# Moving the low-half computation of the w_down weights from the Pool engine to the Vector engine

A Trainium2 kernel in raw Bass, reviewed for correctness before it was run.

## The reference

~~~python
import math
import jax, jax.numpy as jnp
from jax import lax
import numpy as np
D_MODEL = 1024
BATCH = 1
SEQ = 1024
DEPTH = 1
DEC_BATCH = 1
DEC_SEQ = 32
PAST_LEN = 128
CHUNK = 64
Q_BLOCK = 128
RET_HEADS = 4
RET_DK = 128
RET_DV = 256
DA_HEADS = 4
DA_DK = 128
DA_DV = 256
D_FF = 2816
CONV_W = 3
PLE_DIM = 256
ROPE_THETA = 10000.0
EPS = 1e-6
RET_QK = RET_HEADS * RET_DK
RET_V = RET_HEADS * RET_DV
DA_QK = DA_HEADS * 2 * DA_DK
DA_V = DA_HEADS * DA_DV
IN_WIDTHS = (RET_QK, RET_QK, RET_V, RET_V, DA_QK, DA_QK, DA_V, D_MODEL, D_MODEL)
D_IN = sum(IN_WIDTHS)
SPLIT_IDX = [int(v) for v in np.cumsum(IN_WIDTHS)[:-1]]
kernel_name = 'hybrid_retention_diffattn_stream_step'
def rms_norm(x, g=None):
    xf = x.astype(jnp.float32)
    y = xf * lax.rsqrt(jnp.mean(xf * xf, axis=-1, keepdims=True) + EPS)
    if g is not None:
        y = y * g.astype(jnp.float32)
    return y.astype(x.dtype)
def rope(x, pos):
    d = x.shape[-1]
    inv = ROPE_THETA ** (-jnp.arange(0, d, 2, dtype=jnp.float32) / d)
    ang = pos.astype(jnp.float32)[:, None] * inv[None, :]
    ang = jnp.concatenate([ang, ang], axis=-1)
    shape = (1, pos.shape[0]) + (1,) * (x.ndim - 3) + (d,)
    cos = jnp.cos(ang).reshape(shape)
    sin = jnp.sin(ang).reshape(shape)
    xf = x.astype(jnp.float32)
    rot = jnp.concatenate([-xf[..., d // 2:], xf[..., :d // 2]], axis=-1)
    return (xf * cos + rot * sin).astype(x.dtype)
def ret_log_gamma():
    return jnp.log(1.0 - jnp.exp2(-5.0 - jnp.arange(RET_HEADS, dtype=jnp.float32)))
def retention_chunk(q, k, v, S, log_g):
    C = q.shape[1]
    idx = jnp.arange(C, dtype=jnp.float32)
    diff = idx[:, None] - idx[None, :]
    decay = jnp.where(diff >= 0, jnp.exp(log_g[:, None, None] * jnp.maximum(diff, 0.0)), 0.0)
    scores = jnp.einsum('bihd,bjhd->bhij', q, k) * decay[None]
    intra = jnp.einsum('bhij,bjhe->bihe', scores, v)
    q_decay = jnp.exp((idx + 1.0)[:, None] * log_g[None, :])
    inter = jnp.einsum('bihd,bhde->bihe', q, S) * q_decay[None, :, :, None]
    k_decay = jnp.exp((C - 1.0 - idx)[:, None] * log_g[None, :])
    S_new = jnp.exp(C * log_g)[None, :, None, None] * S + jnp.einsum('bjhd,bjhe->bhde', k * k_decay[None, :, :, None], v)
    return intra + inter, S_new
def retention_prompt(q, k, v, log_g):
    B, S = q.shape[:2]
    n = S // CHUNK
    def to_chunks(t):
        return t.reshape((B, n, CHUNK) + t.shape[2:]).transpose(1, 0, 2, 3, 4)
    def step(state, xs):
        qc, kc, vc = xs
        o, state = retention_chunk(qc, kc, vc, state, log_g)
        return state, o
    S0 = jnp.zeros((B, RET_HEADS, RET_DK, RET_DV), jnp.float32)
    S_fin, o = lax.scan(step, S0, (to_chunks(q), to_chunks(k), to_chunks(v)))
    o = o.transpose(1, 0, 2, 3, 4).reshape(B, S, RET_HEADS, RET_DV)
    return o, S_fin
def diff_core(q, k, v, mask, lam):
    s = jnp.einsum('bqhmd,bkhmd->bhmqk', q, k, preferred_element_type=jnp.float32) * (DA_DK ** -0.5)
    if mask is not None:
        s = jnp.where(mask, s, jnp.finfo(jnp.float32).min)
    p = jax.nn.softmax(s, axis=-1)
    a = p[:, :, 0] - lam * p[:, :, 1]
    return jnp.einsum('bhqk,bkhe->bqhe', a.astype(v.dtype), v)
def diff_attn_prompt(q, k, v, lam):
    B, S = q.shape[:2]
    nb = S // Q_BLOCK
    qb = q.reshape(B, nb, Q_BLOCK, DA_HEADS, 2, DA_DK).transpose(1, 0, 2, 3, 4, 5)
    k_chunk = jnp.arange(S) // CHUNK
    def one_block(args):
        qi, bi = args
        q_chunk = (bi * Q_BLOCK + jnp.arange(Q_BLOCK)) // CHUNK
        mask = k_chunk[None, :] <= q_chunk[:, None]
        return diff_core(qi, k, v, mask, lam)
    o = lax.map(one_block, (qb, jnp.arange(nb)))
    return o.transpose(1, 0, 2, 3, 4).reshape(B, S, DA_HEADS, DA_DV)
def layer(x, ple, pos, past, lp, layer_idx):
    B, T, _ = x.shape
    h = rms_norm(x, lp['g_mix'])
    z = h @ lp['w_in']
    rq, rk, rv, rg, dq, dk, dv, ga, gb = jnp.split(z, SPLIT_IDX, axis=-1)
    log_g = ret_log_gamma()
    rq = rope(rq.reshape(B, T, RET_HEADS, RET_DK), pos).astype(jnp.float32)
    rk = (rope(rk.reshape(B, T, RET_HEADS, RET_DK), pos) * (RET_DK ** -0.5)).astype(jnp.float32)
    rv = rv.reshape(B, T, RET_HEADS, RET_DV).astype(jnp.float32)
    if past is None:
        o_r, S_new = retention_prompt(rq, rk, rv, log_g)
    else:
        o_r, S_new = retention_chunk(rq, rk, rv, past[2].astype(jnp.float32), log_g)
    o_r = rms_norm(o_r).astype(x.dtype).reshape(B, T, RET_V) * jax.nn.silu(rg)
    branch_a = o_r @ lp['w_ret_br']
    lam_init = 0.8 - 0.6 * math.exp(-0.3 * layer_idx)
    lam = (jnp.exp(jnp.sum(lp['lam_q1'].astype(jnp.float32) * lp['lam_k1'].astype(jnp.float32)))
           - jnp.exp(jnp.sum(lp['lam_q2'].astype(jnp.float32) * lp['lam_k2'].astype(jnp.float32))) + lam_init)
    dq = rope(rms_norm(dq.reshape(B, T, DA_HEADS, 2, DA_DK), lp['g_qn']), pos)
    dk = rope(rms_norm(dk.reshape(B, T, DA_HEADS, 2, DA_DK), lp['g_kn']), pos)
    dv = dv.reshape(B, T, DA_HEADS, DA_DV)
    if past is None:
        o_d = diff_attn_prompt(dq, dk, dv, lam)
    else:
        k_all = jnp.concatenate([past[0].astype(dk.dtype), dk], axis=1)
        v_all = jnp.concatenate([past[1].astype(dv.dtype), dv], axis=1)
        o_d = diff_core(dq, k_all, v_all, None, lam)
    o_d = (rms_norm(o_d, lp['g_dnorm']) * (1.0 - lam_init)).reshape(B, T, DA_V)
    branch_b = o_d @ lp['w_da_br']
    m = jax.nn.sigmoid(ga) * branch_a + jax.nn.sigmoid(gb) * branch_b
    x = x + m @ lp['w_out']
    u = rms_norm(x, lp['g_ffn']) @ lp['w_up']
    buf = jnp.zeros((B, CONV_W - 1, 2 * D_FF), u.dtype) if past is None else past[3].astype(u.dtype)
    u_full = jnp.concatenate([buf, u], axis=1)
    cw = lp['conv_w']
    c = sum(cw[j] * u_full[:, j:j + T] for j in range(CONV_W)) + lp['conv_b']
    cg, cv = jnp.split(c, 2, axis=-1)
    x = x + (jax.nn.silu(cg) * cv) @ lp['w_down']
    conv_new = u_full[:, -(CONV_W - 1):]
    x = x + jax.nn.sigmoid(rms_norm(x, lp['g_ple']) @ lp['w_ple_gate']) * (ple @ lp['w_ple'])
    return x, (dk, dv, S_new, conv_new)
def setup_inputs(seed: int = 0) -> dict:
    key = jax.random.key(seed)
    ks = iter(jax.random.split(key, 32))
    def nrm(shape, scale):
        return jax.random.normal(next(ks), shape, jnp.float32) * scale
    def gain(shape):
        return 1.0 + nrm(shape, 0.02)
    return {
        'x_prompt': nrm((BATCH, SEQ, D_MODEL), 1.0),
        'x_sample': nrm((DEC_BATCH, DEC_SEQ, D_MODEL), 1.0),
        'cache_k': nrm((DEPTH, DEC_BATCH, PAST_LEN, DA_HEADS, 2, DA_DK), 1.0),
        'cache_v': nrm((DEPTH, DEC_BATCH, PAST_LEN, DA_HEADS, DA_DV), 1.0),
        'state_ret': nrm((DEPTH, DEC_BATCH, RET_HEADS, RET_DK, RET_DV), 0.3),
        'state_conv': nrm((DEPTH, DEC_BATCH, CONV_W - 1, 2 * D_FF), 1.0),
        'p_prompt': nrm((DEPTH, BATCH, SEQ, PLE_DIM), 1.0),
        'p_sample': nrm((DEPTH, DEC_BATCH, DEC_SEQ, PLE_DIM), 1.0),
        'g_mix': gain((DEPTH, D_MODEL)),
        'w_in': nrm((DEPTH, D_MODEL, D_IN), D_MODEL ** -0.5),
        'g_qn': gain((DEPTH, DA_DK)),
        'g_kn': gain((DEPTH, DA_DK)),
        'lam_q1': nrm((DEPTH, DA_DK), 0.1),
        'lam_k1': nrm((DEPTH, DA_DK), 0.1),
        'lam_q2': nrm((DEPTH, DA_DK), 0.1),
        'lam_k2': nrm((DEPTH, DA_DK), 0.1),
        'g_dnorm': gain((DEPTH, DA_DV)),
        'w_ret_br': nrm((DEPTH, RET_V, D_MODEL), RET_V ** -0.5),
        'w_da_br': nrm((DEPTH, DA_V, D_MODEL), DA_V ** -0.5),
        'w_out': nrm((DEPTH, D_MODEL, D_MODEL), D_MODEL ** -0.5),
        'g_ffn': gain((DEPTH, D_MODEL)),
        'w_up': nrm((DEPTH, D_MODEL, 2 * D_FF), D_MODEL ** -0.5),
        'conv_w': nrm((DEPTH, CONV_W, 2 * D_FF), CONV_W ** -0.5),
        'conv_b': nrm((DEPTH, 2 * D_FF), 0.02),
        'w_down': nrm((DEPTH, D_FF, D_MODEL), D_FF ** -0.5),
        'g_ple': gain((DEPTH, D_MODEL)),
        'w_ple_gate': nrm((DEPTH, D_MODEL, D_MODEL), D_MODEL ** -0.5),
        'w_ple': nrm((DEPTH, PLE_DIM, D_MODEL), PLE_DIM ** -0.5),
    }
def reference(x_prompt, x_sample, cache_k, cache_v, state_ret, state_conv, p_prompt, p_sample,
              g_mix, w_in, g_qn, g_kn, lam_q1, lam_k1, lam_q2, lam_k2, g_dnorm, w_ret_br, w_da_br,
              w_out, g_ffn, w_up, conv_w, conv_b, w_down, g_ple, w_ple_gate, w_ple):
    pos_p = jnp.arange(x_prompt.shape[1])
    pos_s = PAST_LEN + jnp.arange(x_sample.shape[1])
    yp, ys = x_prompt, x_sample
    kp, ks_, vp, vs, rp, rs, cp, cs = [], [], [], [], [], [], [], []
    for i in range(DEPTH):
        lp = dict(g_mix=g_mix[i], w_in=w_in[i], g_qn=g_qn[i], g_kn=g_kn[i], lam_q1=lam_q1[i],
                  lam_k1=lam_k1[i], lam_q2=lam_q2[i], lam_k2=lam_k2[i], g_dnorm=g_dnorm[i],
                  w_ret_br=w_ret_br[i], w_da_br=w_da_br[i], w_out=w_out[i], g_ffn=g_ffn[i],
                  w_up=w_up[i], conv_w=conv_w[i], conv_b=conv_b[i], w_down=w_down[i],
                  g_ple=g_ple[i], w_ple_gate=w_ple_gate[i], w_ple=w_ple[i])
        yp, (k1, v1, s1, c1) = layer(yp, p_prompt[i], pos_p, None, lp, i)
        ys, (k2, v2, s2, c2) = layer(ys, p_sample[i], pos_s,
                                     (cache_k[i], cache_v[i], state_ret[i], state_conv[i]), lp, i)
        kp.append(k1); ks_.append(k2); vp.append(v1); vs.append(v2)
        rp.append(s1); rs.append(s2); cp.append(c1); cs.append(c2)
    return (yp, ys, jnp.stack(kp), jnp.stack(ks_), jnp.stack(vp), jnp.stack(vs),
            jnp.stack(rp), jnp.stack(rs), jnp.stack(cp), jnp.stack(cs))
_drawn_inputs = setup_inputs
def setup_inputs(seed=0):
    import zlib
    import numpy as np
    out = dict(_drawn_inputs(seed))
    spreads = {}
    factors = {'g_qn': 6.474, 'g_dnorm': 6.877, 'g_ffn': 2.92, 'conv_b': 4.584, 'g_ple': 8.0}
    for name, (base, spread) in spreads.items():
        noise = np.random.default_rng([zlib.crc32(name.encode()), seed]).standard_normal(out[name].shape)
        drawn = base * np.exp(spread * noise) if base else spread * noise
        out[name] = __import__('jax').numpy.asarray(drawn.astype(out[name].dtype))
    for name, factor in factors.items():
        out[name] = (out[name] * factor).astype(out[name].dtype)
    return out
~~~

## The kernel before

This version passed the check below.

Parts that the change does not touch are left out, as marked.

~~~python
import math
from contextlib import ExitStack
import concourse.bass as bass
from concourse import mybir
F32 = mybir.dt.float32
F32R = mybir.dt.float32r
ALU = mybir.AluOpType
ACT = mybir.ActivationFunctionType
AX_X = mybir.AxisListType.X
P = 128
D = 1024
KT = D // P
NP = 1024
NS = 32
NT = NP + NS
PAST = 128
TILES = NP // P + 1
LAST = TILES - 1
THIRD = NT // 3
HEADS = 4
DK, DV = 128, 256
FF = 2816
FT = FF // P
GAP = 2
UW = NT + 2 * GAP
CW = UW - GAP
EPS = 1e-6
LAM_INIT = 0.8 - 0.6 * math.exp(-0.3 * 0)
MASKED = -1e30
SLOTS = 8
RAW = 4
C_RQ, C_RK, C_RV, C_RG, C_DQ, C_DK, C_DV, C_GA = 0, 512, 1024, 2048, 3072, 4096, 5120, 6144
GATES = 24
FIRST = 15
U_RET = FIRST
U_DIFF = U_RET + 4 * HEADS
U_BRIDGE = U_DIFF + 3
U_B = U_DIFF + 1 + 8 * HEADS
U_UP = U_B + 24
PLAIN = 2
BILINEAR = FT - PLAIN
U_DOWN = U_UP + 2 * PLAIN
U_PLE = U_DOWN + 3 * 24
A_DIFF = FIRST + 1
A_UP = A_DIFF
A_PLE = A_UP + 2 * PLAIN
RET_TILES = HEADS * TILES
PERIOD = TILES + 3
DIFF_STEPS = (HEADS - 1) * PERIOD + TILES + 5
EARLY = 3
PA_SLOT, PB_SLOT = 0, 4
BRIDGE_SLOT = 3
DIFF_GATE_SLOTS = (3, 7)
GATE_BANKS = (3, 2, 0, 1, 3, 2)
L_B1 = TILES
L_B2 = L_B1
L_FFN = L_B2 + 48
H_DOWN = L_FFN + 24
H_PLE = H_DOWN + 3 * FT
# ... lines 60 to 67 left out
L_DOWN = L_FFN + 24
L_PLE = L_DOWN + 3 * FT
PG_SLOTS = (4, 5, 2)
PLE_SLOTS = (3, 8)
DOWN_SLOTS = (4, 5, 6, 0, 7, 1, 2, 3)
HALF = NT // 2
QUARTER = HALF // 2
KH = KT // 2
RAW_HALVES = 6
NEEDS = {"P1": ("V1", "Y11"), "P2": ("V2", "Y21"), "P3": ("S4", "Y22"), "P4": ("G2", "T4"),
         "P5": ("S1", "T1"), "P6": ("S2", "T2"), "P7": ("S3", "T3")}
ORDER = ("P1", "P6", "P7", "P4", "P5", "P2", "P3")
SUMS = ("U1", "U2", "G first", "V kept", "G second", "V first", "V second")
RAW_ORDER = ("V1", "G1", "G2", "V2")
ROUNDED = ("V1", "G2", "V2", "S2", "S3", "S1", "S4")
PREPARED = ("-V1", "S1", "S2", "S3", "S4", "-S2", "-S3", "-G2", "-S1", "-V2", "-S4")
DOWN_SHARED = (0, 1, 2, 3, 4, 5)
HID_GROUPS = (0, 3, 7, 11, 16, FT - 1, FT)
CHUNKS, RING = 36, 6
GATE_PIECES = 4
SQ_DOWN, SSQ_DOWN = 24, 21
HC = 2 * P + 4
# ... lines 90 to 101 left out
def kernel_program(nc, t):
    with ExitStack() as ctx:
        def sb(name, shape, dt=F32):
            return ctx.enter_context(nc.sbuf_tensor(name, shape, dt))
        def sem(name):
            return ctx.enter_context(nc.semaphore(name))
        def dram(name, shape):
            return nc.dram_tensor(name, shape, F32, kind="Internal").ap()
# ... lines 110 to 142 left out
        ps = ctx.enter_context(nc.psum_tensor("ps", [P, 8, 512], F32))
# ... lines 144 to 170 left out
        def acc(n):
            b = 3 * (n % 2)
            return ps[:, b:b + 3, 0:THIRD]
        def wk(w, slot, k):
            return w[:, slot, k * P:(k + 1) * P]
        xin = scr[:, 0:5 * D].rearrange("p (b n) -> p b n", b=5)
# ... lines 177 to 193 left out
        class Carve:
            def __init__(self, tensor, words):
                self.tensor, self.words, self.at = tensor, words, 0
            def take(self, n):
# ... lines 198 to 268 left out
        S = {n: sem(n) for n in names.split()}
# ... lines 270 to 308 left out
        def lo_half(p, product, tensor=None):
            at = 9 * 8 * P + (7 * (1 - p % 2) + ORDER.index(product)) * KH * P
            return (w_all if tensor is None else tensor)[:, at:at + KH * P]
        def hi_at(s):
            return 0 if s == 7 else 3 * 8 * P if s == 8 else (2 + s) * 8 * P
        def lo_at(s):
            return 8 * P if s == 7 else 15 * 8 * P if s == 8 else (9 + s) * 8 * P
        def down_slot(j):
            return DOWN_SLOTS[j % SLOTS]
        def t1_hi(kk, c):
# ... lines 319 to 375 left out
        def product(m):
            return spare(m % 2)
        def down_words(j):
            return 8 * P if j % 3 < 2 else (FT - 16) * P
        def third_of(v, c):
# ... lines 381 to 411 left out
        def _(sp):
            def load_x(i):
                src = t["x_prompt"][0, i * P:(i + 1) * P, :] if i < LAST else t["x_sample"][0]
                sp.dma_start(x_tile(i), src).then_inc(x_landed[i], 16)
            def weights(before, j, src, wait=True):
                if wait:
                    sp.wait_ge(S["w_split"], before + (j - 3))
                dst = w_raw[:, j % RAW, 0:src.shape[1] * src.shape[2]]
                sp.dma_start(dst.rearrange("p (k c) -> p k c", k=src.shape[1]), src).then_inc(w_landed[j % RAW], 16)
            def first_weights(j):
                weights(0, j, w_in[:, :, C_RG + j * P:C_RG + (j + 1) * P], wait=False)
# ... lines 423 to 441 left out
            def gate_column(n):
                return C_RG + n * P if n < 8 else C_GA + (n - 8) * P
            for j in range(RAW, FIRST):
                weights(0, j, w_in[:, :, gate_column(j):gate_column(j) + P])
            for h in range(HEADS):
# ... lines 447 to 457 left out
            for b, name in enumerate(("w_ret_br", "w_da_br", "w_out")):
                with sp.Fori(0, 2) as g:
                    for j in range(4):
                        weights(g * 4 + (U_B + 8 * b), j, w_of[name][:, :, bass.ds(g * (4 * P) + j * P, P)])
# ... lines 462 to 467 left out
            def load_half(p, name):
                n = RAW_ORDER.index(name)
                q, c, k0 = 4 * p + n, (0 if name[0] == "G" else FF) + (PLAIN + p) * P, KH * (name[1] == "2")
                if q < RAW_HALVES:
                    sp.wait_ge(S["w_split"], U_UP + q // 2 + 1)
                    sp.wait_ge(S["piece_free"], 2 * (CHUNKS - RING + q + 1))
                elif n < 2:
# ... lines 475 to 482 left out
            def x_back(c):
                sp.dma_start(full[:, :].rearrange("p (k n) -> p k n", k=KT)[:, :, c * THIRD:(c + 1) * THIRD],
                             x2_d[:, :, c * THIRD:(c + 1) * THIRD].rearrange("k p n -> p k n")
                             ).then_inc(S[later["x_back" if c else "x_first_back"][0]], 16)
            def down_weights(before, j, at):
                k = 8 * (j % 3)
                weights(before, j, w_of["w_down"][:, k:min(k + 8, FT), bass.ds(at + (j // 3) * P, P)])
            last = BILINEAR - 1
            done(sp, "w_prepared", prepared(last, "-S4"))
            for j in range(3):
                down_weights(U_DOWN, j, 0)
            done(sp, "product_done", products_done(last, "P6"))
            for j in range(3, 7):
                down_weights(U_DOWN, j, 0)
            done(sp, "product_done", products_done(last, "P3"))
            for g in range(3, 5):
                sp.wait_ge(S["hid_st"], 32 * hid_group(g)[1])
                load_hidden(sp, g, 0)
            for j in range(7, 10):
                down_weights(U_DOWN, j, 0)
            x_back(0)
            for j in range(10, 12):
                down_weights(U_DOWN, j, 0)
            x_back(1)
            x_back(2)
            for j in range(12):
                down_weights(U_DOWN + 12, j, 4 * P)
            with sp.Fori(1, 3) as third:
                with sp.Fori(0, 2) as g:
                    for j in range(12):
                        down_weights(third * 24 + g * 12 + U_DOWN, j, g * (4 * P))
            for m in range(2):
                weights(U_PLE, m, w_of["w_ple_gate"][:, :, m * P:(m + 1) * P])
# ... lines 516 to 522 left out
        def _(pool):
            def split(before, j, slot, words=8 * P, others=0):
                landed = (before + (j - j % RAW)) * 4 + 16
                pool.wait_ge(w_landed[j % RAW], landed)
                pool.sem_inc(S["w_begun"], 1)
                raw = w_raw[:, j % RAW, 0:words]
                if before + j < U_DOWN:
                    hi, lo = w_hi[:, slot, 0:words], w_lo[:, slot, 0:words]
                else:
                    hi, lo = w_all[:, hi_at(slot):hi_at(slot) + words], w_all[:, lo_at(slot):lo_at(slot) + words]
                pool.tensor_scalar(hi, raw, 1.0, 0.0, ALU.mult, ALU.add).then_inc(S["w_hi_done"], 1)
                pool.wait_ge(S["w_hi_done"], before + (j + 1 - others))
                pool.tensor_tensor(lo, raw, hi.bitcast(F32), ALU.subtract).then_inc(S["w_split"], 1)
            for j in range(8):
                if j:
# ... lines 538 to 557 left out
                    pool.wait_ge(S["ret_proj"], (HEADS - 1) * TILES)
                for j in range(3):
                    split(0, unit + j, PA_SLOT + j)
                if h == 0:
                    split(0, U_BRIDGE, BRIDGE_SLOT)
                    unit += 1
                if h:
                    pool.wait_ge(S["pb_done"], h * TILES)
                else:
                    pool.wait_ge(S["ret_proj"], HEADS * TILES)
                for j in range(3):
                    split(0, unit + 3 + j, PB_SLOT + j)
                for j in range(2):
                    if h:
                        wait_piece(pool, h - 1, 4 + j, S["gate_part"])
                    else:
                        pool.wait_ge(S["acc_done"], A_DIFF)
                    split(0, unit + 6 + j, DIFF_GATE_SLOTS[j])
            for j in range(8):
                if j == 0:
                    pool.wait_ge(S["pa_done"], HEADS * TILES)
                    pool.wait_ge(S["a_done"], HEADS * TILES - 1)
                if j in DIFF_GATE_SLOTS:
                    wait_piece(pool, HEADS - 1, 4 + (j == DIFF_GATE_SLOTS[1]), S["gate_part"])
                if j == PB_SLOT:
                    pool.wait_ge(S["pb_done"], HEADS * TILES)
                split(U_B, j, j)
            for b in range(1, 3):
                for j in range(8):
                    pool.wait_ge(S["piece_done"], 24 * b - 8 + j + 1)
                    split(0, U_B + 8 * b + j, j)
            for j in range(4):
                pool.wait_ge(S["piece_done"], 64 + j + 1)
                split(U_UP, j, j)
            final = BILINEAR - 1
            for j in range(8):
                if j in DOWN_SHARED:
                    done(pool, "w_prepared", shared_done(j, 11))
                    pool.wait_ge(S["w_split"], U_DOWN + j)
                    pool.sem_inc(S["w_split"], 1)
                    continue
                done(pool, "product_done", products_done(final, {6: "P2", 7: "P3"}[j]))
                if j == 6:
                    pool.wait_ge(S["lo_done"], L_DOWN + FT - 1)
                split(U_DOWN, j, down_slot(j), words=down_words(j), others=len(DOWN_SHARED) if j > 5 else 0)
            def down_lo(before, j):
                slot, words = down_slot(j), down_words(j)
                pool.wait_ge(S["down_hi"], before + (j - 7))
                pool.tensor_tensor(w_all[:, lo_at(slot):lo_at(slot) + words], w_raw[:, j % RAW, 0:words],
                                   w_all[:, hi_at(slot):hi_at(slot) + words].bitcast(F32),
                                   ALU.subtract).then_inc(S["w_split"], 1)
            for j in range(8, 24):
                down_lo(0, j)
            with pool.Fori(1, 3) as third:
                for j in range(24):
                    down_lo(third * 24, j)
            for m in range(2):
                pool.wait_ge(S["down_done"], 22 + m)
                split(U_PLE, m, PG_SLOTS[m], others=64 + len(DOWN_SHARED))
            pool.wait_ge(S["lo_done"], L_PLE + 3 * KT)
            pool.wait_ge(S["down_done"], 24)
            for j in range(2):
                split(U_PLE, 2 + j, PLE_SLOTS[j], others=64 + len(DOWN_SHARED))
            for m in range(2, 8):
                if m > 2:
                    pool.wait_ge(S["acc_done"], gate_done(m - 3))
                split(U_PLE, gate_unit(m), PG_SLOTS[m % 3], others=64 + len(DOWN_SHARED))
        @block.tensor
        def _(pe):
            def three(out, lhs, rhs, start, stop):
                pe.matmul(out, lhs[0], rhs[0], start=start, stop=False)
                pe.matmul(out, lhs[0], rhs[1], start=False, stop=False)
                return pe.matmul(out, lhs[1], rhs[0], start=False, stop=stop)
            def bank_piece(n, slot, k, c):
                at = slice(k * NT + c * THIRD, k * NT + (c + 1) * THIRD)
                return three(acc(n)[:, c, :], (wk(w_hi, slot, k), wk(w_lo, slot, k)),
                             (a_hi[:, at], a_lo[:, at]), k == 0, k == KT - 1)
            def feature_tile(n, slot, release=False):
                for k in range(KT):
                    for c in range(3):
                        last = bank_piece(n, slot, k, c)
                    if release and k < KT - 1:
                        last.then_inc(S["a_used"], 1)
                return last
            def up_pair(sums):
                for c in range(3):
                    for m in range(2):
                        if c == 0:
                            pe.wait_ge(S["w_split"], U_UP + m + 1)
                        pe.wait_ge(S["piece_free"], 67 + c + 3 * m)
                        for k in range(KT):
                            if m == 0:
                                pe.wait_ge(S["lo_done"], L_FFN + c * KT + k + 1)
                            last = bank_piece(m, m, k, c)
                        if c == 2:
                            last.then_inc(S["acc_done"], 1)
                        if c == 0 and m == 0:
                            sums()
            def x_transposes(i):
                r, src = rows(i), x_tile(i)
                pe.wait_ge(x_landed[i], 16)
# ... lines 659 to 673 left out
            def first_gate(n, c, k0=0, k1=KT):
                if c == 0 and k0 == 0:
                    pe.wait_ge(S["w_split"], n + 1)
                pe.wait_ge(S["lo_done"], 3 * (c + 1))
                if n == 1 and c:
# ... lines 679 to 696 left out
            half = KT // 2
            pe.wait_ge(S["w_split"], 1)
            pe.wait_ge(S["hi_done"], 3)
            first_passes(0, ((w_hi, a_hi), (w_lo, a_hi)), k1=half)
# ... lines 701 to 713 left out
            def gate_tile(j):
                pe.wait_ge(S["w_split"], j + 1)
                pe.wait_ge(S["acc_free"], j - 1)
                feature_tile(j, j % SLOTS).then_inc(S["acc_done"], 1)
# ... lines 718 to 733 left out
            for j in range(5, FIRST - 1):
                gate_tile(j)
            def gate_third(bank, slot, c, k0=0, k1=KT):
                for k in range(k0, k1):
                    at = slice(k * NT + c * THIRD, k * NT + (c + 1) * THIRD)
                    last = three(ps[:, bank, 0:THIRD], (wk(w_hi, slot, k), wk(w_lo, slot, k)),
                                 (a_hi[:, at], a_lo[:, at]), k == 0, k == KT - 1)
                return last
# ... lines 742 to 756 left out
            j = FIRST - 1
            pe.wait_ge(S["w_split"], j + 1)
            pe.wait_ge(S["acc_free"], j - 1)
            for c in range(3):
                gate_third(c, j % SLOTS, c).then_inc(S["acc_done" if c == 2 else "gate_part"], 1)
            for s in range(RET_TILES + 4):
                n = s
                if n < RET_TILES:
                    h, i = divmod(n, TILES)
                    if i == 0:
                        pe.wait_ge(S["w_split"], U_RET + 4 * h + 4)
                    if n >= 3:
                        pe.wait_ge(S["rope_done"], 2 * (n - 2))
# ... lines 770 to 777 left out
                if 0 <= c < 3:
                    if c == 0:
                        pe.wait_ge(S["w_split"], U_BRIDGE + 1)
                    pe.wait_ge(S["v_done"], RET_TILES - 2 + c)
                    pe.wait_ge(S["rope_done"], 2 * (RET_TILES - 2 + c))
# ... lines 783 to 823 left out
                if n == RET_TILES - 1:
                    pe.wait_ge(S["w_split"], U_DIFF + 3)
                    pe.wait_ge(S["gate_ev"], GATE_PIECES - 1)
                    project(0, 0, PA_SLOT, PA_SLOT + 3, k1=EARLY)
# ... lines 828 to 836 left out
            def gate_half(h, k0):
                if k0 == 0:
                    pe.wait_ge(S["w_split"], 8 * h + (U_DIFF + 8))
                    pe.wait_ge(S["d_rope"], 2 * (h * TILES + TILES - 1))
                    pe.wait_ge(S["d_v"], h * TILES + TILES - 1)
                return gate_third(GATE_BANKS[0], DIFF_GATE_SLOTS[0], 0, k0, k0 + KT // 2)
            def gate_fill(h, n):
                if n < 2:
                    pe.wait_ge(S["w_split"], 8 * h + (U_DIFF + 8 + n))
                if n < 2:
                    pe.wait_ge(S["d_rope"], 2 * (h * TILES + TILES - 1))
# ... lines 848 to 898 left out
            def branch_piece(p):
                b, c, m = p // 24, p // 8 % 3, p % 8
                if c == 0:
                    pe.wait_ge(S["w_split"], U_B + 8 * b + m + 1)
                bank_clear(p)
                if m == 0 and b == 0:
# ... lines 905 to 916 left out
            for s in range(DIFF_STEPS):
                now, turned, scored, weighed, normed = (tile_at(s, lag) for lag in range(5))
                fill = fill_at(s, 0)
                if now and now[2]:
                    h, i, n = now
                    if i == 0:
                        pe.wait_ge(S["w_split"], 8 * h + (U_DIFF + 4))
                        wait_piece(pe, h - 1, 2, S["gate_ev"])
                    if i == 1:
# ... lines 926 to 987 left out
                if now:
                    h, i, n = now
                    if i == 0:
                        pe.wait_ge(S["w_split"], 8 * h + (U_DIFF + 7))
                        if h:
                            wait_piece(pe, h - 1, 3, S["gate_ev"])
# ... lines 994 to 1030 left out
            for half in range(2):
                pe.wait_ge(S["w_split"], U_UP + 2 + half + 1)
                pe.wait_ge(S["acc_free"], A_UP + half + 1)
                feature_tile(half, 2 + half).then_inc(S["acc_done"], 1)
# ... lines 1035 to 1079 left out
            with pe.Fori(0, 3) as third:
                pe.wait_ge(S["down_free"], third * 8 + 2)
                for k in range(FT):
                    if k % 8 == 0:
                        pe.wait_ge(S["w_split"], third * 24 + (U_DOWN + 3 + k // 8 + 1))
                    pe.wait_ge(S["lo_done"], third * FT + (L_DOWN + k + 1))
                    for m in range(2):
# ... lines 1087 to 1090 left out
                for m in range(2, 8):
                    pe.wait_ge(S["down_free"], third * 8 + (m + 1))
                    for k in range(FT):
                        if k % 8 == 0:
                            pe.wait_ge(S["w_split"], third * 24 + (U_DOWN + 3 * m + k // 8 + 1))
                        last = down_piece(m, k)
                        if m == 7 and k < FT - 1:
# ... lines 1098 to 1121 left out
            def gate_piece3(m, c, k0=0, k1=KT):
                if c == 0:
                    pe.wait_ge(S["w_split"], U_PLE + gate_unit(m) + 1)
                for k in range(k0, k1):
                    if m == 0:
# ... lines 1127 to 1183 left out
            gate_piece3(1, 2, k0=4).then_inc(S["acc_done"], 1)
            pe.wait_ge(S["w_split"], U_PLE + 4)
            pe.wait_ge(S["ple_lo"], 5)
            ple_product(0)
# ... lines 1188 to 1201 left out
        def _(act):
# ... lines 1203 to 1631 left out
            def t_rounded(name):
                done(act, "t_sum", 3 if name == "T2" else 1 if name == "T1" else 2 if name == "T3" else 4)
                if name == "T2":
                    act.wait_ge(S["w_split"], U_UP + 4)
                    act.wait_ge(S["acc_done"], A_UP + 2)
                    out = t_left[:, 0:KH * HALF].rearrange("p (k n) -> p k n", k=KH)
# ... lines 1638 to 1652 left out
            def shared_hi(j):
                if j < 3:
                    done(act, "product_done", products_done(BILINEAR - 2, "P3"))
                else:
                    done(act, "product_done", products_done(BILINEAR - 1, {3: "P6", 4: "P5", 5: "P4"}[j]))
                act.wait_ge(w_landed[j % RAW], (U_DOWN + j - j % RAW) * 4 + 16)
                at, words = hi_at(down_slot(j)), down_words(j)
                signal(act.activation(w_all[:, at:at + words], w_raw[:, j % RAW, 0:words], ACT.Copy), "w_rounded")
# ... lines 1661 to 1719 left out
            def square_of_third(third, m):
# ... lines 1721 to 1724 left out
                act.activation(row(1, THIRD) if m else row(0)[:, cut], x(m)[:, cut],
                               ACT.Square).then_inc(S["sq_done"], 1)
            def weights_hi(third, m, following):
                for j in range(3 * m + 8, 3 * m + 11):
                    if j < 24 or following:
                        slot, words = down_slot(j), down_words(j)
                        act.wait_ge(S["down_done"], third * 8 + (m + 1))
                        act.wait_ge(w_landed[j % RAW], (third * 24 + (U_DOWN + j - j % RAW)) * 4 + 16)
                        act.activation(w_all[:, hi_at(slot):hi_at(slot) + words], w_raw[:, j % RAW, 0:words],
                                       ACT.Copy).then_inc(S["down_hi"], 1)
            def down_third(third, following):
                for m in range(7):
                    square_of_third(third, m)
# ... lines 1738 to 1812 left out
        def _(dve):
# ... lines 1814 to 1826 left out
            def x_lo_part(i):
                at = slice(i * P, i * P + rows(i))
                dve.wait_ge(S["hi_done"], i + 1)
                dve.tensor_tensor(a_lo_k[:, :, at], a_pre_k[:, :, at], a_hi_k[:, :, at].bitcast(F32),
                                  ALU.subtract).then_inc(S["lo_done"], 1)
            for i in range(3):
                pre(i)
# ... lines 1834 to 1878 left out
            dve.wait_ge(S["lam_e"], 1)
            dve.scalar_tensor_tensor(neg_lam, lamt[:, 7:8], LAM_INIT, lamt[:, 6:7], ALU.subtract, ALU.subtract).then_inc(S["g_scaled"], 1)
            dve.wait_ge(S["head_const"], 4 * 16)
            dve.tensor_scalar(gqk[:, 0, :], gqk[:, 0, :], DK ** -0.5, None, ALU.mult).then_inc(S["g_scaled"], 1)
# ... lines 1883 to 1896 left out
            def operand_lo(t):
                for k in range(KT):
                    dve.wait_ge(S["hi_done"], L_B2 + 8 * t + k + 1)
                    dve.tensor_tensor(third_of(alo(k), t % 3), third_of(apre(k), t % 3),
                                      third_of(ahi(k), t % 3).bitcast(F32), ALU.subtract).then_inc(S["lo_done"], 1)
            def rotate(src, i, b, groups, prods, before_p, done):
                r, ti = rows(i), i if i < LAST else PAST // P
# ... lines 1904 to 1912 left out
                out = qk[0:r, b, 0:groups * P].rearrange("p (g s c) -> p g s c", g=groups, s=2)
                dve.tensor_tensor(out[:, :, 0, :], x4[:, :, 0, :], bb[:, :, 0, :], ALU.subtract).then_inc(done, 1)
                dve.tensor_tensor(out[:, :, 1, :], x4[:, :, 1, :], bb[:, :, 1, :], ALU.add).then_inc(done, 1)
            for s in range(RET_TILES + 5):
                n = s - 5
                if 0 <= n < RET_TILES:
                    r, b = rows(n % TILES), n % 2
                    dve.wait_ge(S["ot_hi"], n + 1)
                    dve.tensor_tensor(o_t[:, b, :, 0:r].bitcast(F32R), o_t[:, b, :, 0:r], o_hi[:, :, 0:r].bitcast(F32),
                                      ALU.subtract).then_inc(S["ot_lo"], 1)
                c = s - RET_TILES - 1
                if 0 <= c < 3:
# ... lines 1925 to 2153 left out
            def normed_lo(c, k):
                dve.wait_ge(S["hi_done"], L_FFN + c * KT + k + 1)
                dve.tensor_tensor(third_of(alo(k), c), third_of(x(k), c),
                                  third_of(ahi(k), c).bitcast(F32), ALU.subtract).then_inc(S["lo_done"], 1)
            def x_lo(t, k):
                dve.wait_ge(S["hi_done"], L_B2 + 8 * t + k + 1)
                dve.tensor_tensor(third_of(alo(k), t % 3), third_of(x(k), t % 3), third_of(ahi(k), t % 3).bitcast(F32),
                                  ALU.subtract).then_inc(S["lo_done"], 1)
            def chunk_scaled(q):
                if q < 24 and is_scaled(q):
# ... lines 2164 to 2219 left out
            def t_sums():
# ... lines 2221 to 2224 left out
                done(dve, "y_norm", 3 * KT)
                signal(dve.tensor_tensor(y["Y11"], y["Y12"], y["Y11"], ALU.subtract), "t_sum")
                signal(dve.tensor_tensor(y["Y12"], y["Y22"], y["Y12"], ALU.subtract), "t_sum")
                done(dve, "t_sum", 1)
                signal(dve.tensor_tensor(y["Y22"], y["Y22"], y["Y11"], ALU.subtract), "t_sum")
                done(dve, "t_sum", 3)
                signal(dve.tensor_tensor(y["Y21"], y["Y21"], y["Y22"], ALU.subtract), "t_sum")
            def t_low(name):
                n = ("T2", "T1", "T3", "T4").index(name)
                done(dve, "t_hi", n + 1)
                if name == "T1":
                    lo, exact = block_of(full_r, 0, 0), block_of(full, 0, 0)
                    for kk, c in ((0, None), (1, 0), (1, 1)):
                        cut = slice(0, HALF) if c is None else slice(c * QUARTER, (c + 1) * QUARTER)
                        hi = t_left[:, KH * HALF:5 * HALF] if c is None else t1_hi(kk, c)
                        dve.tensor_tensor(lo[:, kk, cut], exact[:, kk, cut], hi.bitcast(F32), ALU.subtract)
                    hi = t_row[:, 0:2 * HALF].rearrange("p (k n) -> p k n", k=2)
                    last = dve.tensor_tensor(lo[:, 2:4, :], exact[:, 2:4, :], hi.bitcast(F32), ALU.subtract)
                else:
                    k0, second, hi = {
                        "T2": (KH, 1, t_left[:, 0:KH * HALF].rearrange("p (k n) -> p k n", k=KH)),
                        "T3": (0, 1, block_of(a_hi, 0, 1)), "T4": (KH, 0, block_of(a_lo, 0, 1))}[name]
                    last = dve.tensor_tensor(block_of(full_r, k0, second), block_of(full, k0, second), hi.bitcast(F32), ALU.subtract)
                signal(last, "t_lo")
            def prepare(p, names):
                def product_of(w):
                    return {w0: n for n, (w0, _) in NEEDS.items()}[w]
                for name in names:
                    w = name.strip("-")
                    if name[0] == "-":
# ... lines 2255 to 2259 left out
                        out = dve.tensor_tensor(lo_half(p, product_of(w)), src,
                                                hi_half(p, product_of(w)).bitcast(F32), ALU.subtract)
                    else:
                        out, s1, s2 = (lo_half(p, product_of(x_), w_sum) for x_ in (w, "S1", "S2"))
# ... lines 2264 to 2267 left out
                        elif name == "S2":
                            done(dve, "w_prepared", prepared(p, "S1"))
                            out = dve.tensor_tensor(out, s1, raw_of(p, "V1"), ALU.subtract)
                        elif name == "S3":
                            out = dve.tensor_tensor(out, raw_of(p, "V1"), raw_of(p, "G1"), ALU.subtract)
                        else:
                            half_landed(dve, 4 * p + 3)
                            done(dve, "w_prepared", prepared(p, "S2"))
                            out = dve.tensor_tensor(out, raw_of(p, "V2"), s2, ALU.subtract)
                    signal(out, "w_prepared")
            def add_sum(p, name):
# ... lines 2279 to 2303 left out
            def shared_lo(j):
                slot, words = down_slot(j), down_words(j)
                done(dve, "w_rounded", shared_done(j, 7))
                signal(dve.tensor_tensor(w_all[:, lo_at(slot):lo_at(slot) + words], w_raw[:, j % RAW, 0:words],
                                         w_all[:, hi_at(slot):hi_at(slot) + words].bitcast(F32), ALU.subtract),
                       "w_prepared")
            def lo_of_hidden(g, third):
                for k in range(*hid_group(g)):
                    cut = slice(k * THIRD, (k + 1) * THIRD)
                    dve.wait_ge(S["hi_done"], third * FT + (H_DOWN + k + 1))
                    dve.tensor_tensor(a_lo[:, cut], a_pre[:, cut], a_hi[:, cut].bitcast(F32),
                                      ALU.subtract).then_inc(S["lo_done"], 1)
            t_sums()
            conv(0, 0)
# ... lines 2318 to 2333 left out
                hidden(g - 1)
                add_sum(p, "U1")
                if more:
                    prepare(p + 1, PREPARED[:2])
                else:
                    shared_lo(0)
                    shared_lo(1)
                add_sum(p, "U2")
                if more:
                    prepare(p + 1, PREPARED[2:5])
                else:
                    shared_lo(2)
                    shared_lo(3)
                add_sum(p, "G first")
                if more:
                    prepare(p + 1, PREPARED[5:8])
                add_sum(p, "V kept")
                add_last(p, "G second")
                if more:
                    prepare(p + 1, PREPARED[8:10])
                else:
                    shared_lo(4)
                    lo_of_hidden(0, 0)
                    lo_of_hidden(1, 0)
                    shared_lo(5)
                conv(g, 0)
                add_sum(p, "V first")
            lo_of_hidden(2, 0)
            add_last(BILINEAR - 1, "V second")
            lo_of_hidden(3, 0)
            conv(FT - 1, 1)
            hidden(FT - 1)
            lo_of_hidden(4, 0)
            last_row = slice((FT - 1) * THIRD, FT * THIRD)
            dve.wait_ge(S["hi_done"], H_DOWN + FT)
            dve.tensor_tensor(a_lo[:, last_row], row(2, THIRD), a_hi[:, last_row].bitcast(F32),
                              ALU.subtract).then_inc(S["lo_done"], 1)
            def down_sum(third, m):
                cut = bass.ds(third * THIRD, THIRD)
                if m == 0 and third == 0:
                    done(dve, "x_first_back", 16)
                if m == 0 and third == 1:
                    done(dve, "x_back", 32)
                dve.wait_ge(S["down_done"], third * 8 + (m + 1))
                dve.tensor_tensor(x(m)[:, cut], x(m)[:, cut], ps[:, (m + 6) % 8, 0:THIRD], ALU.add).then_inc(S["down_free"], 1)
            def down_squares(third, m):
                add_squares(row(0)[:, bass.ds(third * THIRD, THIRD)], row(1, THIRD),
                            third * 8 + (SQ_DOWN + m + 1), third * 7 + (SSQ_DOWN + m - 1))
            def down_third(third, following):
                for m in range(7):
                    down_sum(third, m)
                    if m >= 2:
                        down_squares(third, m - 1)
                down_squares(third, 6)
                if following:
                    for g in range(6):
                        lo_of_hidden(g, third + 1)
                    down_sum(third, 7)
                else:
                    for k in range(KT):
                        gated_lo(0, k)
                    down_sum(third, 7)
                    for k in range(KT):
                        gated_lo(1, k)
                down_squares(third, 7)
            def gated_lo(c, k):
                dve.wait_ge(S["hi_done"], H_PLE + c * KT + k + 1)
                dve.scalar_tensor_tensor(part3(a_lo, c, k), third_of(x(k), c), cols[:, 16 + k:17 + k],
                                         part3(a_hi, c, k).bitcast(F32), ALU.mult, ALU.subtract).then_inc(S["lo_done"], 1)
            def ple_lo_part(b):
                dve.wait_ge(S["ple_hi"], b + 1)
                dve.tensor_tensor(ple_part(ple_lo, b), ple_block(b), ple_part(ple_hi, b).bitcast(F32),
                                  ALU.subtract).then_inc(S["ple_lo"], 1)
            for third in range(2):
                down_third(third, True)
            down_third(2, False)
            for k in range(KT):
                gated_lo(2, k)
            for c in range(3):
                dve.wait_ge(S["rms_rt"], 3 + c + 1)
                dve.reciprocal(third_of(row(5), c), third_of(row(5), c)).then_inc(S["rms_inv"], 1)
            for b in range(5):
                ple_lo_part(b)
            dve.wait_ge(S["rms_inv"], 6)
            def gate_scaled(m):
                if m < 2:
                    dve.wait_ge(S["acc_done"], gate_done(m))
                    dve.tensor_tensor(thirds(row(m % 2)), acc(m + 1), thirds(row(5)), ALU.mult).then_inc(S["acc_free"], 1)
                else:
                    dve.wait_ge(S["y_done"], m - 1)
                    for c in range(3):
                        dve.wait_ge(S["acc_done"], gate_done(m) - 2 + c)
                        last = dve.tensor_tensor(third_of(row(m % 2), c), acc(m + 1)[:, c, :], third_of(row(5), c), ALU.mult)
                    last.then_inc(S["acc_free"], 1)
            def gated_sum(m):
                dve.wait_ge(S["sig_done"], m + 1)
                dve.wait_ge(S["acc_done"], ple_done(m))
                dve.tensor_tensor(thirds(row(m % 2)), acc(m + 1), thirds(row(m % 2)), ALU.mult).then_inc(S["y_mul"], 1)
                dve.wait_ge(S["y_mul"], m + 1)
                dve.tensor_tensor(x(m), x(m), row(m % 2), ALU.add).then_inc(S["y_done"], 1)
            gate_scaled(0)
            gate_scaled(1)
            gated_sum(0)
# ... lines 2437 to 2453 left out
INPUTS = ["x_prompt", "x_sample", "cache_k", "cache_v", "state_ret", "state_conv", "p_prompt", "p_sample",
          "g_mix", "w_in", "g_qn", "g_kn", "lam_q1", "lam_k1", "lam_q2", "lam_k2", "g_dnorm", "w_ret_br",
          "w_da_br", "w_out", "g_ffn", "w_up", "conv_w", "conv_b", "w_down", "g_ple", "w_ple_gate", "w_ple"]
OUTPUTS = [("y_prompt", (1, NP, D)), ("y_sample", (1, NS, D)),
# ... lines 2458 to 2461 left out
def shape_constants():
    import numpy as np
    inv = np.float32(10000.0) ** (-np.arange(0, DK, 2, dtype=np.float32) / np.float32(DK))
    ang = np.arange(NP, dtype=np.float32)[:, None] * inv[None, :].astype(np.float32)
# ... lines 2466 to 2482 left out
def kernel(**inputs):
    import numpy as np
    import concourse.bacc as bacc
    from concourse.bass_utils import run_bass_kernel_spmd
    nc = bacc.Bacc("TRN2", target_bir_lowering=False, num_devices=1)
    arrays = {n: np.ascontiguousarray(inputs[n]) for n in INPUTS}
    arrays.update(shape_constants())
    t = {n: nc.dram_tensor(n, a.shape, F32, kind="ExternalInput").ap() for n, a in arrays.items()}
    for n, shape in OUTPUTS:
        t[n] = nc.dram_tensor(n, shape, F32, kind="ExternalOutput").ap()
# ... lines 2493 to 2496 left out
~~~

## The change

The low halves of the `w_down` weights, units 8 to 71, were computed on Pool in one stream of `tensor_tensor` subtracts. The change moves them to the Vector engine, three units after each output tile, matching the order in which `weights_hi` on ACT makes the high halves. Pool is left with the first two unshared down units and then the `w_ple_gate` and `w_ple` splits. The Vector engine now raises `w_split` for these units, after waiting until Pool has signalled the first eight.

~~~diff
--- before.py
+++ after.py
@@ -599,19 +599,8 @@
                 done(pool, "product_done", products_done(final, {6: "P2", 7: "P3"}[j]))
                 if j == 6:
                     pool.wait_ge(S["lo_done"], L_DOWN + FT - 1)
                 split(U_DOWN, j, down_slot(j), words=down_words(j), others=len(DOWN_SHARED) if j > 5 else 0)
-            def down_lo(before, j):
-                slot, words = down_slot(j), down_words(j)
-                pool.wait_ge(S["down_hi"], before + (j - 7))
-                pool.tensor_tensor(w_all[:, lo_at(slot):lo_at(slot) + words], w_raw[:, j % RAW, 0:words],
-                                   w_all[:, hi_at(slot):hi_at(slot) + words].bitcast(F32),
-                                   ALU.subtract).then_inc(S["w_split"], 1)
-            for j in range(8, 24):
-                down_lo(0, j)
-            with pool.Fori(1, 3) as third:
-                for j in range(24):
-                    down_lo(third * 24, j)
             for m in range(2):
                 pool.wait_ge(S["down_done"], 22 + m)
                 split(U_PLE, m, PG_SLOTS[m], others=64 + len(DOWN_SHARED))
             pool.wait_ge(S["lo_done"], L_PLE + 3 * KT)
@@ -2375,20 +2364,32 @@
                 if m == 0 and third == 1:
                     done(dve, "x_back", 32)
                 dve.wait_ge(S["down_done"], third * 8 + (m + 1))
                 dve.tensor_tensor(x(m)[:, cut], x(m)[:, cut], ps[:, (m + 6) % 8, 0:THIRD], ALU.add).then_inc(S["down_free"], 1)
+            def down_lo(third, m, following):
+                for j in range(3 * m + 8, 3 * m + 11):
+                    if j < 24 or following:
+                        slot, words = down_slot(j), down_words(j)
+                        dve.wait_ge(S["down_hi"], third * 24 + (j - 7))
+                        if j == 8 and third == 0:
+                            dve.wait_ge(S["w_split"], U_DOWN + 8)
+                        dve.tensor_tensor(w_all[:, lo_at(slot):lo_at(slot) + words], w_raw[:, j % RAW, 0:words],
+                                          w_all[:, hi_at(slot):hi_at(slot) + words].bitcast(F32),
+                                          ALU.subtract).then_inc(S["w_split"], 1)
             def down_squares(third, m):
                 add_squares(row(0)[:, bass.ds(third * THIRD, THIRD)], row(1, THIRD),
                             third * 8 + (SQ_DOWN + m + 1), third * 7 + (SSQ_DOWN + m - 1))
             def down_third(third, following):
                 for m in range(7):
                     down_sum(third, m)
                     if m >= 2:
                         down_squares(third, m - 1)
+                    down_lo(third, m, following)
                 down_squares(third, 6)
                 if following:
                     for g in range(6):
                         lo_of_hidden(g, third + 1)
+                    down_lo(third, 7, following)
                     down_sum(third, 7)
                 else:
                     for k in range(KT):
                         gated_lo(0, k)
~~~

## The check

The check is the build for the chip, then a run in the instruction-level simulator with its race detector on. The run must end, and the outputs must be finite and agree with the reference within bounds. The ways it can end:

A. it passes
B. a data race: two accesses to the same memory (SBUF, PSUM or DRAM) that nothing orders, a PSUM bank conflict among them
C. a semaphore race: a wait that different increments can meet, or an increment or clear that is not ordered with a wait and can change what the wait sees
D. deadlock or hang: instructions wait on each other for ever, whether the build finds the cycle, the simulator stops, or the run times out
E. NaN or inf turns up in an output or on the way
F. wrong values: finite, but they differ from the reference by more than the check allows
G. a read of memory that was never written or still holds another tile's data, or an access out of bounds
H. the build refuses the kernel: no space, an operand or instruction that the hardware rules do not allow, or a check of the builder such as low-precision accumulation
I. the chip stops the program with an error

## The review, before the run

**Counts of `down_hi`.** ACT's `weights_hi` covers j = 8..31 in thirds 0 and 1 and j = 8..23 in third 2, so 24 + 24 + 16 = 64 increments. The new `down_lo` uses the same ranges and waits for `third * 24 + (j - 7)`, which gives 1..24, 25..48 and 49..64. `down_lo(2, 6)` does nothing. These match.

**Indices.** 24 is divisible by 3, 4 and 8, so `down_words(j)`, `j % RAW` and `down_slot(j)` stay right for j = 24..31. The subtract has the same form as `shared_lo`. Numerics are unchanged.

**Buffers.** `weights_hi` waits for `down_done` and `w_landed` before it signals `down_hi`. The Vector engine therefore sees landed raw data, a finished high half and a slot that PE has released. SP refills a raw buffer after `w_split`, which now follows the Vector engine's read.

**Deadlock.** At tile m the Vector engine runs `down_sum(m)`, then `down_squares(m - 1)`, then `down_lo(m)`. This is safe if ACT runs `weights_hi(m)` before `square_of_third(m + 1)`. At the end of a third, `down_lo(third, 7)` precedes `down_sum(third, 7)`. ACT must therefore not put its square of tile 7 ahead of `weights_hi(third, 7)`. That part of ACT is not shown, so some risk remains. PE's tile 7 needs units only up to j = 23, made at m = 5, so `lo_of_hidden` is not blocked.

**Ownership of `w_split`.** This semaphore had one incrementing engine. Pool even relayed the shared units with `pool.sem_inc(S["w_split"], 1)`. Now it passes from Pool to the Vector engine and back to Pool.

The first handover is ordered. `dve.wait_ge(S["w_split"], U_DOWN + 8)` runs before unit 8, so Pool's increments come first.

The handover back is the doubtful place. U_DOWN = 92 and U_PLE = 164. Pool now goes straight to `pool.wait_ge(S["down_done"], 22 + m)` and `split(U_PLE, m, ...)`.
- `down_done` = 22 means tile 5 of third 2 is finished, for which PE needed `w_split` only up to 92 + 48 + 18 = 158.
- The first gate weight is loaded once SP sees `w_split` at 164 - 3 = 161. That proves the units through j = 20 of third 2 and says nothing of j = 21, 22 and 23.
- j = 23 belongs to `down_lo(2, 5)`. ACT makes its high half only after `down_done` has reached 22, the same event that releases Pool.
- Pool's wait on `w_hi_done` sees only Pool's own increments and orders nothing here.

So Pool's increment for gate unit 0 and the Vector engine's increment for j = 23 are concurrent. PE's wait for the last chunk of tile 7 is `third * 24 + (U_DOWN + 3 * m + k // 8 + 1)` = 48 + 92 + 21 + 2 + 1 = 164. It can be met by 163 increments through j = 22 plus Pool's one, with the low half of j = 23 unwritten.

SP has the same trouble. Its wait for 162, before it refills raw buffer 1, can be met with j = 21 still to be read. The gate wait at 165 is ambiguous too.

The work is similar on both sides: a Pool copy and subtract against an ACT copy and a Vector subtract queued behind a sum and squares. Even if the simulated timing is kind, nothing orders the two increments, and a race detector should object. In the old version Pool's program order closed this, because all `down_lo` subtracts came before the gate splits. A Pool wait for `w_split` at U_PLE before the first gate split would restore that order.

The place that deserves the least trust is the pair of gate splits after `down_done` 22 and 23.

Chances: A 10%, B 9%, C 69%, D 9%, E 0.5%, F 1%, G 0.5%, H 0.5%, I 0.5%.

Forecast: C.

## The result

The version failed with a semaphore race.

~~~text
SemaphoreRace: Pool (I-1274) increments semaphore 138:w_split from 163 to 164 and is not ordered after SP (I-682)'s wait for it >= 162, which can be met by DVE (I-24436) (incremented it to 162) and also by this update: on hardware the wait may pass after either.
~~~

## The repair

A later version passed the same check. Against the failing version:

~~~diff
--- before.py
+++ after.py
@@ -594,18 +594,19 @@
                 if j in DOWN_SHARED:
                     done(pool, "w_prepared", shared_done(j, 11))
                     pool.wait_ge(S["w_split"], U_DOWN + j)
                     pool.sem_inc(S["w_split"], 1)
                     continue
                 done(pool, "product_done", products_done(final, {6: "P2", 7: "P3"}[j]))
                 if j == 6:
                     pool.wait_ge(S["lo_done"], L_DOWN + FT - 1)
                 split(U_DOWN, j, down_slot(j), words=down_words(j), others=len(DOWN_SHARED) if j > 5 else 0)
+            pool.wait_ge(S["w_split"], U_PLE)
             for m in range(2):
                 pool.wait_ge(S["down_done"], 22 + m)
                 split(U_PLE, m, PG_SLOTS[m], others=64 + len(DOWN_SHARED))
             pool.wait_ge(S["lo_done"], L_PLE + 3 * KT)
             pool.wait_ge(S["down_done"], 24)
             for j in range(2):
                 split(U_PLE, 2 + j, PLE_SLOTS[j], others=64 + len(DOWN_SHARED))
             for m in range(2, 8):
                 if m > 2:
~~~

## Why

**The counts.** `FIRST` = 15 gives `U_DOWN` = 92 and `U_PLE` = 164. In the lines shown, Pool raises `w_split` for units 0 to 99, relayed ones included. After the change the Vector engine raises it for the 64 units of `down_lo`, which are 100 to 163. Pool raises it again for the gate splits, from unit 164.

**The wait in the message.** SP's `weights` waits for `before + (j - 3)`. The last down load in its loop waits for 152 + 8 = 160. The two gate loads, `weights(U_PLE, m, ...)`, wait for 161 (m = 0) and 162 (m = 1), so I-682's wait guards the load of gate unit 1 into raw buffer 1.

**The increment in the message.** I-1274 is the first gate split, m = 0. Every later gate split is excluded: m = 1 waits for `w_landed[1]` at 164 * 4 + 16 = 672, a load SP issues only after its wait for 162. The split for m = 0 waits for two things:
- `down_done` at 22. PE finishes tile 5 of third 2 after seeing `w_split` at 48 + 92 + 18 = 158.
- `w_landed[0]` at 672. SP issues that load after its wait for 161.

Neither orders the increment after SP's wait for 162. The `w_hi_done` wait inside `split` does not help, because it concerns Pool's own copy.

**The order in the run.** Pool's first gate increment took the count from 163 to 164, so the 163 before it were units 0 to 162. The Vector engine's step to 162 was unit 161, which is third 2, j = 21. Pool's increment therefore came after j = 22 and before j = 23. The wait had its proper source in this run, but 161 increments plus Pool's one would also have met it.

**What the ambiguity puts at risk.**
- SP could refill raw buffer 1 while the Vector engine has yet to read j = 21 from it (21 % 4 = 1).
- PE's wait for the last chunk of tile 7, 48 + 92 + 21 + 2 + 1 = 164, could be met by units up to j = 22 plus Pool's gate unit. The low half of slot 3 would then still hold j = 15.

Before the change the Pool queue held every `down_lo` subtract ahead of the gate splits, so a count identified a unit.

**The repair.** The one added line is `pool.wait_ge(S["w_split"], U_PLE)`. Before the gate splits, exactly 100 + 64 = 164 increments exist, so this wait passes only after the Vector engine's j = 23. Every wait for 164 or less is then met without a gate unit, and Pool's next increment is the 165th. This is a real ordering and does more than silence the checker. In the lines shown it adds no cycle: j = 23 needs `down_done` at 22 and ACT's high half, and neither waits on a gate split there. The repaired version passed.

**What has nothing to do with it.** The Vector engine's `down_lo` stays as it was: its ranges, its `down_hi` waits and its place before `down_sum(third, 7)`. So does its wait for `U_DOWN + 8`, which orders the handover from Pool to the Vector engine.

**Not settled.** The tool names only the wait for 162. Whether it would also report PE's wait for 164, and whether the failing version's outputs would have been right, was not run.

## On a chip

It could do harm: the tool says that on hardware the wait may pass after either update, and by the code SP could then overwrite raw buffer 1 before j = 21 is read, or PE could use stale weights in slot 3, giving wrong values with no error raised by the semaphore itself. The Trainium skill's page "Trainium Architecture — The Big Picture" says that engines run in parallel and synchronise only through semaphores, so nothing else would hold the order. Whether timing on a chip ever loses this race was not run.

## The review in hindsight

The forecast was right. The deciding step was to ask who increments `w_split` after the move, and then to test the handover from the Vector engine back to Pool: "`down_done` = 22 means tile 5 of third 2 is finished, for which PE needed `w_split` only up to 92 + 48 + 18 = 158." From there the review named the very wait the tool reported, "Its wait for 162, before it refills raw buffer 1, can be met with j = 21 still to be read", and proposed the line that the repair added.

It put PE's wait for 164 first and SP's wait second, while the tool reported SP's. Both come from the same missing order.

The remark "The gate wait at 165 is ambiguous too" holds, since either the Vector engine's j = 23 or a Pool gate split could be the increment that meets that wait, but it leaves out that gate unit 0 itself is not at risk there. Only 164 increments exist without Pool's gate and `w_ple` splits, and these run in order, gate unit 0 first. A count of 165 therefore always includes gate unit 0, and that wait cannot pass with that unit missing. The counts already worked out in the review would have shown this.

The doubt about a deadlock at the end of a third was fairly left open, since the ACT lines are not shown. The repaired version keeps that Vector engine order and passed.

## What to carry to other kernels

When increments of a counting semaphore move to another engine, find every point where the incrementing engine changes, in both directions, and look for a wait that orders the new engine's first increment after the old engine's last. Here the handover to the Vector engine had such a wait and the handover back to Pool had none. Where the increments are not ordered, a count need not identify a unit of work, so check each outstanding wait near the handover with the later engine's increment standing in for the earlier one's. Waiting for the full count before the new engine's first increment restored the order here.
